# Rescheduling the hidden-activation hand-off between PE, ScalarE and VectorE in the SwiGLU block loop

A Trainium2 kernel in raw Bass, reviewed for correctness before it was run.

## The reference

~~~python
import math
import jax
import jax.numpy as jnp
from jax import lax
import numpy as np
D_MODEL = 2048
BATCH = 1
SEQ = 256
DEPTH = 2
N_MIXERS = 2
N_ATTN_LAYERS = (DEPTH + 1) // 2
N_CONV_LAYERS = DEPTH // 2
HEAD_DIM = 128
N_HEADS = D_MODEL // HEAD_DIM
N_KV_HEADS = 4
N_REP = N_HEADS // N_KV_HEADS
IDX_HEADS = 16
IDX_DIM = 64
TOPK_MAX = 256
Q_BLOCK = 128
CONV_WIDTH = 3
FFN_HIDDEN = int(math.ceil(8 * D_MODEL / 3 / 256) * 256)
ROPE_THETA = 10000.0
RMS_EPS = 1e-6
Q_COLS = N_HEADS * HEAD_DIM
KV_COLS = N_KV_HEADS * HEAD_DIM
QI_COLS = IDX_HEADS * IDX_DIM
ATTN_IN_COLS = Q_COLS + 2 * KV_COLS + QI_COLS + IDX_DIM + IDX_HEADS
ATTN_SPLITS = (Q_COLS, Q_COLS + KV_COLS, Q_COLS + 2 * KV_COLS,
               Q_COLS + 2 * KV_COLS + QI_COLS, Q_COLS + 2 * KV_COLS + QI_COLS + IDX_DIM)
kernel_name = "hybrid_dsa_shortconv_swiglu"
def _rmsnorm(x, g):
    xf = x.astype(jnp.float32)
    y = xf * lax.rsqrt(jnp.mean(xf * xf, axis=-1, keepdims=True) + RMS_EPS)
    return (y * g.astype(jnp.float32)).astype(x.dtype)
def _rope_tables(seq_len, dim):
    inv_freq = 1.0 / (ROPE_THETA ** (jnp.arange(0, dim, 2, dtype=jnp.float32) / dim))
    ang = jnp.arange(seq_len, dtype=jnp.float32)[:, None] * inv_freq[None, :]
    return jnp.cos(ang)[None, :, None, :], jnp.sin(ang)[None, :, None, :]
def _rope(x, cos, sin):
    xf = x.astype(jnp.float32)
    x1, x2 = jnp.split(xf, 2, axis=-1)
    out = jnp.concatenate([x1 * cos - x2 * sin, x2 * cos + x1 * sin], axis=-1)
    return out.astype(x.dtype)
def _dsa_mixer(h, w_in, q_norm, k_norm, w_out):
    B, S, _ = h.shape
    proj = h @ w_in
    q, k, v, qi, ki, wi = jnp.split(proj, ATTN_SPLITS, axis=-1)
    q = q.reshape(B, S, N_HEADS, HEAD_DIM)
    k = k.reshape(B, S, N_KV_HEADS, HEAD_DIM)
    v = v.reshape(B, S, N_KV_HEADS, HEAD_DIM)
    qi = qi.reshape(B, S, IDX_HEADS, IDX_DIM)
    ki = ki.reshape(B, S, 1, IDX_DIM)
    cos_h, sin_h = _rope_tables(S, HEAD_DIM)
    cos_i, sin_i = _rope_tables(S, IDX_DIM)
    q = _rope(_rmsnorm(q, q_norm), cos_h, sin_h)
    k = _rope(_rmsnorm(k, k_norm), cos_h, sin_h)
    qi = _rope(qi, cos_i, sin_i)
    ki = _rope(ki, cos_i, sin_i)[:, :, 0, :]
    wi = wi * (IDX_HEADS ** -0.5 * IDX_DIM ** -0.5)
    topk = min(TOPK_MAX, S // 4)
    key_pos = jnp.arange(S)
    batch_idx = jnp.arange(B)[:, None, None]
    scale = HEAD_DIM ** -0.5
    def block(qb):
        start = qb * Q_BLOCK
        tq = start + jnp.arange(Q_BLOCK)
        qi_b = lax.dynamic_slice_in_dim(qi, start, Q_BLOCK, axis=1)
        wi_b = lax.dynamic_slice_in_dim(wi, start, Q_BLOCK, axis=1)
        q_b = lax.dynamic_slice_in_dim(q, start, Q_BLOCK, axis=1)
        rel = jax.nn.relu(jnp.einsum('bqhd,bsd->bqhs', qi_b, ki).astype(jnp.float32))
        idx_score = jnp.einsum('bqhs,bqh->bqs', rel, wi_b.astype(jnp.float32))
        causal = key_pos[None, None, :] <= tq[None, :, None]
        idx_score = jnp.where(causal, idx_score, -jnp.inf)
        _, sel = lax.top_k(idx_score, topk)
        k_sel = k[batch_idx, sel]
        v_sel = v[batch_idx, sel]
        q_g = q_b.reshape(B, Q_BLOCK, N_KV_HEADS, N_REP, HEAD_DIM)
        logits = jnp.einsum('bqgrd,bqkgd->bqgrk', q_g, k_sel).astype(jnp.float32) * scale
        valid = (sel <= tq[None, :, None])[:, :, None, None, :]
        p = jax.nn.softmax(jnp.where(valid, logits, -jnp.inf), axis=-1).astype(v.dtype)
        o = jnp.einsum('bqgrk,bqkgd->bqgrd', p, v_sel)
        return o.reshape(B, Q_BLOCK, N_HEADS * HEAD_DIM)
    o = lax.map(block, jnp.arange(S // Q_BLOCK))
    o = jnp.transpose(o, (1, 0, 2, 3)).reshape(B, S, N_HEADS * HEAD_DIM)
    return o @ w_out
def _shortconv_mixer(h, w_in, conv_w, w_out):
    proj = h @ w_in
    b_gate, c_gate, u = jnp.split(proj, 3, axis=-1)
    z = c_gate * u
    zp = jnp.pad(z, ((0, 0), (CONV_WIDTH - 1, 0), (0, 0)))
    y = conv_w[0] * zp[:, :-2] + conv_w[1] * zp[:, 1:-1] + conv_w[2] * zp[:, 2:]
    return (b_gate * y) @ w_out
def _swiglu(h, w_gate, w_up, w_down):
    return (jax.nn.silu(h @ w_gate) * (h @ w_up)) @ w_down
def setup_inputs(seed: int = 0) -> dict:
    key = jax.random.key(seed)
    ks = jax.random.split(key, 16)
    f32 = jnp.float32
    def w(k, shape, fan_in):
        return jax.random.normal(k, shape, f32) * (fan_in ** -0.5)
    def gain(k, shape):
        return 1.0 + 0.02 * jax.random.normal(k, shape, f32)
    na, nc = N_ATTN_LAYERS, N_CONV_LAYERS
    return {
        "x": jax.random.normal(ks[0], (BATCH, SEQ, D_MODEL), f32),
        "attn_norm": gain(ks[1], (na, D_MODEL)),
        "attn_w_in": w(ks[2], (na, D_MODEL, ATTN_IN_COLS), D_MODEL),
        "attn_q_norm": gain(ks[3], (na, HEAD_DIM)),
        "attn_k_norm": gain(ks[4], (na, HEAD_DIM)),
        "attn_w_out": w(ks[5], (na, N_HEADS * HEAD_DIM, D_MODEL), N_HEADS * HEAD_DIM),
        "conv_norm": gain(ks[6], (nc, D_MODEL)),
        "conv_w_in": w(ks[7], (nc, D_MODEL, 3 * D_MODEL), D_MODEL),
        "conv_w": w(ks[8], (nc, CONV_WIDTH, D_MODEL), CONV_WIDTH),
        "conv_w_out": w(ks[9], (nc, D_MODEL, D_MODEL), D_MODEL),
        "ffn_norm": gain(ks[10], (DEPTH, D_MODEL)),
        "ffn_w_gate": w(ks[11], (DEPTH, D_MODEL, FFN_HIDDEN), D_MODEL),
        "ffn_w_up": w(ks[12], (DEPTH, D_MODEL, FFN_HIDDEN), D_MODEL),
        "ffn_w_down": w(ks[13], (DEPTH, FFN_HIDDEN, D_MODEL), FFN_HIDDEN),
    }
def reference(x, attn_norm, attn_w_in, attn_q_norm, attn_k_norm, attn_w_out,
              conv_norm, conv_w_in, conv_w, conv_w_out,
              ffn_norm, ffn_w_gate, ffn_w_up, ffn_w_down):
    for i in range(DEPTH):
        j = i // N_MIXERS
        if i % N_MIXERS == 0:
            x = x + _dsa_mixer(_rmsnorm(x, attn_norm[j]), attn_w_in[j], attn_q_norm[j],
                               attn_k_norm[j], attn_w_out[j])
        else:
            x = x + _shortconv_mixer(_rmsnorm(x, conv_norm[j]), conv_w_in[j], conv_w[j], conv_w_out[j])
        x = x + _swiglu(_rmsnorm(x, ffn_norm[i]), ffn_w_gate[i], ffn_w_up[i], ffn_w_down[i])
    return x
_drawn_inputs = setup_inputs
def setup_inputs(seed=0):
    import zlib
    import numpy as np
    out = dict(_drawn_inputs(seed))
    spreads = {}
    factors = {'attn_q_norm': 8.0, 'attn_k_norm': 8.0, 'conv_norm': 2.828, 'ffn_norm': 3.277}
    for name, (base, spread) in spreads.items():
        noise = np.random.default_rng([zlib.crc32(name.encode()), seed]).standard_normal(out[name].shape)
        drawn = base * np.exp(spread * noise) if base else spread * noise
        out[name] = jnp.asarray(drawn.astype(out[name].dtype))
    for name, factor in factors.items():
        out[name] = (out[name] * factor).astype(out[name].dtype)
    return out
~~~

## The kernel before

This version passed the check below.

Parts that the change does not touch are left out, as marked.

~~~python
from contextlib import ExitStack
import numpy as np
import concourse.bass as bass
from concourse import mybir
from concourse.alu_op_type import AluOpType as ALU
ACT = mybir.ActivationFunctionType
F32 = mybir.dt.float32
F32R = mybir.dt.float32r
AX_X = mybir.AxisListType.X
P = 128
TOK = 256
D = 2048
KT = D // P
HEADS, KV, REP, HD = 16, 4, 4, 128
IH, ID = 16, 64
F = 5632
FT = F // P
TOPK = 64
EPS = 1e-6
RING = 4
SLOT = 1024
WIDE, NARROW = 512, 256
COLS = ((0, 128), (128, 384))
FILL = -3.0e38
TAKEN = -3.3e38
DROP = -1.0e30
S_KI = 0
S_QI = S_KI + 4
S_QKV = S_QI + 4 * 4
S_AO = S_QKV + KV * 12
S_GU0 = S_AO + 4 * 8
S_DN0 = S_GU0 + (FT // 4) * 16
S_CV = S_DN0 + 4 * 22
S_CO = S_CV + 4 * 24
S_GU1 = S_CO + 4 * 8
S_DN1 = S_GU1 + (FT // 4) * 16
S_END = S_DN1 + 4 * 22
BLOCKS = FT // 4
def trunk(nc, x, attn_w_in, attn_w_out, conv_w_in, conv_w_out, w_gate, w_up, w_down,
          gains, head_gains, conv_taps, tables, mats, bounds, out):
    with ExitStack() as ctx:
        def sb(name, shape, dt=F32, stack=ctx):
            return stack.enter_context(nc.sbuf_tensor(name, shape, dt))
        def sem(name):
            return ctx.enter_context(nc.semaphore(name))
# ... lines 46 to 130 left out
        ps = ctx.enter_context(nc.psum_tensor("ps", [P, 8, 512], F32))
        COS_H, SIN_H, COS_I, SIN_I = (tab[:, i, :] for i in range(4))
        ps_heads = ps[:, 4:7, :].rearrange("p b c -> p (b c)")
        IDENT, MEAN_D = (mat[:, i, :] for i in range(2))
        MEAN_H, ROT_H, ROT_I, DUP, DUP_ROT = (mat_a[:, i, :] for i in range(5))
# ... lines 136 to 248 left out
        def heads(ap, a):
            return (ap[:, 0:512] if a == 0 else ap[:, 512:1536]).rearrange("p (h c) -> p h c", h=4)
        def merged(*steps):
            out = {}
            for part_steps in steps:
# ... lines 254 to 256 left out
        X_BANKS = (2, 6)
        STREAM_BANKS = ((0, 2), (2, 4), (0, 2))
        QI_BANKS = ((0, 2), (2, 4))
        START_WIDTHS = (4 * (ID + IH), SLOT)
        ROW_BANKS = ((2, 3), (0, 1))
        LATE_BANKS = ((0, 1), (2, 3))
        P1, P2, P3, P4, P5, P6, P7, P8 = 0, 2, 4, 3, 1, 6, 7, 5
        MIXED_PAIRS = (3, 6)
        MIXED_K = tuple(2 * kp for kp in MIXED_PAIRS)
        EVICTS = 8
        EVICT_NO = {P6: 1, P7: 2, P2: 4, P4: 5, P5: 6, P3: 7, P8: 8}
        TURN_BANK, B_BANK, FFN_TURN = 4, 6, 6
        INDEX_SLOTS = 16
# ... lines 270 to 341 left out
        def _(pe):
# ... lines 343 to 370 left out
            def stream_rows(n, banks, tiles, operand, ready=None, place=0, after=None, first_half=None):
                for s in range(tiles // 2):
                    pe.wait_ge(lo_done, n + s + 1)
                    slot = (place + s) % RING
                    for kk in range(2):
                        k = 2 * s + kk
                        if ready is not None:
                            ready(k)
                        cols = slice(kk * WIDE, (kk + 1) * WIDE)
                        for a in range(2):
# ... lines 381 to 385 left out
                            mm = pe.matmul(bank, lo, w_hi[:, slot, cols], start=False, stop=k == tiles - 1)
                            if first_half is not None and k == tiles - 1 and a == 0:
                                mm.then_inc(first_half, 1)
                    mm.then_inc(slot_used, 1)
# ... lines 390 to 410 left out
            def turn_x(j):
# ... lines 412 to 414 left out
                turn_rows(res[:, :, WIDE * j:WIDE * (j + 1)], X_BANKS[j % 2]).then_inc(res_turned, 1)
            def turn_res(q, j):
                pe.wait_ge(res_added, 4 * (q - 1) + j + 1)
                if j and q == 2:
                    pe.wait_ge(xs_ready, 4 * q + j)
                elif j:
                    pe.wait_ge(x_scaled, 16 * (q // 2) + 4 * j)
                elif q == 1:
                    pe.wait_ge(o_read, 2 * KV)
                elif q == 2:
                    pe.wait_ge(hidden_ready, BLOCKS)
                else:
                    pe.wait_ge(y_ready, 4)
# ... lines 428 to 522 left out
            def group(g, p, after_kv, after_q01, after_q23):
                n = S_QKV + 12 * g
                if p is None:
                    pe.wait_ge(qi_summed, 4)
                else:
                    pe.wait_ge(qkv_summed, 3 * g)
                stream(n, (0, 1), NARROW, KT, xs_tile, after=after_kv)
                if p is None:
                    pe.wait_ge(qi_summed, 5)
                stream(n + 4, (2, 3), NARROW, KT, xs_tile, after=after_q01)
                pe.wait_ge(qkv_summed, 3 * g + 1)
                stream(n + 8, (0, 1), NARROW, KT, xs_tile, after=after_q23)
                if p is None:
                    pe.wait_ge(rel_done, 4)
                else:
# ... lines 538 to 542 left out
                group(g, g - 1, {1: [lambda: turn_q23(g - 1), lambda: vars_q(g - 1)], 3: [lambda: logits(g - 1)]},
                      {}, {0: [lambda: turn_prob(g - 1)], 1: [lambda: outputs(g - 1)]})
            def ao_ready(k):
                if k in (0, KT - REP):
                    pe.wait_ge(o_read, 2 * KV if k else 2 * (KV - 1))
            last = KV - 1
            for j in range(4):
                if j < 2:
                    pe.wait_ge(qkv_summed, 3 * KV - 1 + j)
                else:
                    pe.wait_ge(res_added, j - 1)
                after = {0: [lambda: turn_q23(last), lambda: vars_q(last)], 1: [lambda: logits(last)],
                         4: [lambda: turn_prob(last), lambda: outputs(last)]}
                stream_rows(S_AO + 8 * j, ROW_BANKS[j % 2], KT, hs, None if j else ao_ready,
                            after={2: [lambda: turn_res(1, j - 1)]} if j else after)
            def turn_hidden(blocks):
                pe.wait_ge(hid_made, 2 * blocks + 2)
                turn_rows(act_rows, FFN_TURN).then_inc(hid_turned, 1)
            def product(bank, x_of, b_hi, b_lo, start, stop):
                hi, lo = x_of
                pe.matmul(ps[:, bank, :], hi, b_hi, start=start, stop=False)
                pe.matmul(ps[:, bank, :], hi, b_lo, start=False, stop=False)
                return pe.matmul(ps[:, bank, :], lo, b_hi, start=False, stop=stop)
            def x_half(k, a):
                return xs[:, k, a * P:(a + 1) * P], xs[:, k, TOK + a * P:TOK + (a + 1) * P]
            def x_mixed(s, form):
                return sx[:, s, form, 0:P], sx[:, s, form, P:TOK]
            def half_slot(slot, kk):
                cols = slice(kk * WIDE, (kk + 1) * WIDE)
                return w_hi[:, slot, cols], w_lo[:, slot, cols]
            def plain_pair(n, kp, bank_free):
                ends = kp == KT // 2 - 1
                for side, products in enumerate((((P2, lambda k: x_half(k, 0)), (P4, lambda k: x_half(k, 1))),
                                                 ((P3, lambda k: x_half(k, 0)), (P8, lambda k: x_half(k, 1))))):
                    slot = (2 * kp + side) % RING
                    pe.wait_ge(lo_done, n + 2 * kp + side + 1)
                    for bank, x_of in products:
                        if kp == 0:
                            bank_free(bank)
                        for kk in range(2):
                            mm = product(bank, x_of(2 * kp + kk), *half_slot(slot, kk),
                                         kp == 0 and kk == 0, ends and kk == 1)
                    mm.then_inc(slot_used, 1)
            def mixed_pair(n, kp, units, bank_free):
                s = MIXED_PAIRS.index(kp)
                first, last = s == 0, s == len(MIXED_PAIRS) - 1
                k1, k2 = 2 * kp, 2 * kp + 1
                g, u = 2 * kp % RING, (2 * kp + 1) % RING
                if first:
                    for bank in (P1, P5, P6, P7):
                        bank_free(bank)
                pe.wait_ge(lo_done, n + 2 * kp + 1)
                product(P1, x_half(k1, 0), *half_slot(g, 0), first, last)
                product(P2, x_half(k2, 0), *half_slot(g, 1), False, False).then_inc(slot_used, 1)
                pe.wait_ge(lo_done, n + 2 * kp + 2)
                product(P3, x_mixed(s, 2), *half_slot(u, 1), False, False)
                product(P5, x_mixed(s, 0), *half_slot(u, 0), first, last).then_inc(slot_used, 1)
                pe.wait_ge(t_ready, 2 * units + s + 1)
                product(P6, x_mixed(s, 1), t_hi[:, 1, :], t_lo[:, 1, :], first, last)
                product(P4, x_half(k2, 1), t_hi[:, 2, :], t_lo[:, 2, :], False, False)
                product(P7, x_mixed(s, 3), t_hi[:, 0, :], t_lo[:, 0, :], first, last).then_inc(t_used, 1)
            def ffn(layer, first, q):
                done = BLOCKS * layer
                def free_at_first(bank):
                    if bank in (P2, P4):
                        pe.wait_ge(res_added, 4 * q - 1)
                    elif bank in (P1, P5):
                        pe.wait_ge(res_added, 4 * q)
                    elif bank in (P6, P7):
                        pe.wait_ge(x_scaled, 16 * layer + 16)
                def body(i, first_time):
                    n = first + 16 * i
                    units = done + i
                    def free_later(bank):
                        if bank == P1:
                            pe.wait_ge(p1_taken, units)
                        else:
                            pe.wait_ge(evicted, EVICTS * (units - 1) + EVICT_NO[bank])
                        if bank in (P6, P7):
                            pe.wait_ge(hidden_ready, units)
                    bank_free = free_at_first if first_time else free_later
                    for kp in range(KT // 2):
                        if first_time and kp % 2 == 0:
                            pe.wait_ge(xs_ready, 4 * q + kp // 2 + 1)
                        if kp in MIXED_PAIRS:
                            mixed_pair(n, kp, units, bank_free)
                        else:
                            plain_pair(n, kp, bank_free)
                        if kp == 1:
                            if first_time:
                                turn_res(q, 3)
                            else:
                                turn_hidden(units - 1)
                body(0, True)
                with pe.Fori(1, BLOCKS) as i:
                    body(i, False)
            def hidden_wait(blocks):
                def ready(k):
                    if k in (0, FT - 4):
                        pe.wait_ge(hidden_ready, blocks if k else blocks - 1)
                return ready
            ffn(0, S_GU0, 1)
            for j in range(4):
                if j == 0:
                    pe.wait_ge(p1_taken, BLOCKS)
                    pe.wait_ge(evicted, EVICTS * (BLOCKS - 1) + EVICT_NO[P5])
                elif j == 1:
                    pe.wait_ge(evicted, EVICTS * (BLOCKS - 1) + EVICT_NO[P4])
                else:
                    pe.wait_ge(res_added, 4 + j - 1)
                stream_rows(S_DN0 + 22 * j, LATE_BANKS[j % 2], FT, hs, None if j else hidden_wait(BLOCKS), 22 * j,
                            {2: [(lambda: turn_res(2, j - 1)) if j else lambda: turn_hidden(BLOCKS - 1)]})
            def turn_z(i):
                pe.wait_ge(z_made, 2 * i + 2)
                if i:
                    pe.wait_ge(y_ready, i)
                else:
                    pe.wait_ge(xs_ready, 12)
                turn_rows(act_rows, TURN_BANK).then_inc(z_turned, 1)
            def turn_b(i):
                pe.wait_ge(b_taken, 2 * i + 2)
                pe.wait_ge(z_copied, i + 1)
                turn_rows(b_rows, TURN_BANK).then_inc(b_turned, 1)
            for i in range(4):
# ... lines 667 to 671 left out
                stream_rows(n, LATE_BANKS[0], KT, xs, None if i else xs_wait(2),
                            after={1: [lambda: turn_b(i - 1)]} if i else {2: [lambda: turn_res(2, 3)]})
                if i:
                    pe.wait_ge(z_made, 2 * i)
# ... lines 676 to 684 left out
            for j in range(4):
                if j == 0:
                    pe.wait_ge(z_made, 8)
                elif j == 1:
                    pe.wait_ge(c_taken, 8)
                else:
                    pe.wait_ge(res_added, 8 + j - 1)
                stream_rows(S_CO + 8 * j, ROW_BANKS[j % 2], KT, hs, None if j else y_wait,
                            after={2: [lambda: turn_res(3, j - 1)]} if j else {1: [lambda: turn_b(3)]})
            ffn(1, S_GU1, 3)
            for j in range(4):
                if j == 0:
                    pe.wait_ge(p1_taken, 2 * BLOCKS)
                    pe.wait_ge(evicted, EVICTS * (2 * BLOCKS - 1) + EVICT_NO[P5])
                elif j == 1:
                    pe.wait_ge(evicted, EVICTS * (2 * BLOCKS - 1) + EVICT_NO[P4])
                else:
                    pe.wait_ge(out_ready, j - 1)
                stream_rows(S_DN1 + 22 * j, LATE_BANKS[j % 2], FT, hs, None if j else hidden_wait(2 * BLOCKS), 22 * j,
                            None if j else {2: [lambda: turn_hidden(2 * BLOCKS - 1)]},
                            half_made if j == 3 else None)
        @block.scalar
        def _(act):
            def split(first, slots, per_loop=0, i=0, at=0, after_first=None):
                for j in range(at, at + slots):
                    n = first + per_loop * i + j
                    if after_first is not None:
                        act.wait_ge(t_first, after_first)
                    act.wait_ge(loaded[j % RING], 16 * ((first + j) // RING + 1) + 16 * (per_loop // RING) * i)
# ... lines 714 to 736 left out
            def forms_high(q, j):
                done = 4 * (q // 2) + j
                act.wait_ge(res_turned, 4 * q + j + 1)
                act.wait_ge(mixed_step, 4 * (2 * (q // 2) + j // 2))
                act.wait_ge(xs_ready, 4 * q + j)
                for m in range(4):
                    k = 4 * j + m
                    nc.scalar.activation(scaled[:, m, :], ps[:, FFN_TURN + m // 2, TOK * (m % 2):TOK * (m % 2 + 1)],
                                         ACT.Copy, scale=gain[:, q, k:k + 1]).then_inc(x_scaled, 1)
                act.wait_ge(x_scaled, 4 * done + 4)
                nc.scalar.activation(xs[:, 4 * j:4 * j + 4, 0:TOK], scaled[:, :, :], ACT.Copy).then_inc(x_hi, 1)
            def mixed_x_high(q, j):
                act.wait_ge(mixed_step, 4 * (2 * (q // 2) + j // 2 + 1))
                nc.scalar.activation(sx[:, j // 2, :, 0:P], mixed, ACT.Copy).then_inc(mixed_hi, 1)
            def take_root(q):
                act.wait_ge(ss_summed, q)
                nc.scalar.activation(root[:, q, :], ssum[:, q, :], ACT.Sqrt, bias=eps[:, 0:1],
                                     scale=1.0 / D).then_inc(root_taken, 1)
            def steps_between(first, slots, steps, per_loop=0, i=0, at=0):
                for j in range(slots):
                    split(first, 1, per_loop, i, at + j)
                    for step in steps.get(j, ()):
                        step()
            act.dma_start(gain.ap(), gains).then_inc(in_gain, 16)
# ... lines 761 to 794 left out
            def qkv_halves(g, u):
                if u == 0 and isinstance(g, int):
                    act.wait_ge(qi_summed, 5)
                else:
# ... lines 799 to 809 left out
            def gain_q(g, u):
                act.wait_ge(qkv_scaled, 3 * g + 2 + u)
                if u == 0 and isinstance(g, int):
                    act.wait_ge(qi_ready, 4)
                elif not isinstance(g, int) or g:
                    act.wait_ge(q_cos, g)
                    act.wait_ge(q_var, g)
# ... lines 817 to 850 left out
            def head_steps(p, at):
                steps = ([lambda: qkv_halves(p, 2)], [lambda: root_k(p), lambda: gain_q(p, 1), lambda: values(p)],
                         [lambda: root_q(p)], [lambda: exps(p)], [lambda: copy_pt(p)])
                return merged(*({slot: some} for slot, some in zip(at, steps)))
            def group(g, steps):
                for j in range(12):
                    if j < RING:
                        act.wait_ge(v_loaded[j], 16 * g + 16)
                    split(S_QKV, 1, 12, g, j)
                    for step in steps.get(j, ()):
                        step()
            index_steps = {6: [ki_halves, lambda: stat(0)], 7: [lambda: qi_halves(0)], 9: [weights_of_heads],
                           11: [lambda: qi_halves(1)], 12: [lambda: relu(0)], 15: [lambda: qi_halves(2)]}
            steps_between(S_QI, INDEX_SLOTS - 4, {at - 4: some for at, some in index_steps.items()}, at=4)
            group(0, merged({0: [lambda: relu(1)], 3: [lambda: qi_halves(3)], 4: [lambda: relu(2)]},
                            kv_q01_steps(0), {7: [lambda: relu(3)]}))
            with act.Fori(1, KV) as g:
                group(g, merged(head_steps(g - 1, (1, 3, 5, 8, 11)), kv_q01_steps(g), {11: [lambda: out_high(g - 1)]}))
            last_head_steps = merged(head_steps(KV - 1, (1, 1, 2, 5, 7)), {7: [lambda: out_high(KV - 1)]})
            def norm_steps(q, j):
                if q == 2:
                    steps = {4: [lambda: res_square(q, j)], 6: [lambda: res_high(q, j)]}
                else:
                    steps = {4: [lambda: res_square(q, j)], 6: [lambda: forms_high(q, j)]}
                    if j % 2:
                        steps = merged(steps, {7 if j < 3 else 8: [lambda: mixed_x_high(q, j)]})
                return steps if j < 3 else merged(steps, {9: [lambda: take_root(q)]})
            def take_p1(units, n):
                act.wait_ge(slot_used, n + 2 * MIXED_PAIRS[-1] + 1)
                act.wait_ge(t_ready, 2 * units + 2)
                nc.scalar.activation(gate_rows[:, 0, :], ps[:, P1, :], ACT.Copy).then_inc(p1_taken, 1)
            def silu(units, q):
                for a in range(2):
                    act.wait_ge(evicted, EVICTS * units + EVICT_NO[P2] + a)
                    nc.scalar.activation(gate_rows[:, a, :], gate_rows[:, a, :], ACT.Silu,
                                         scale=rs[:, q, a:a + 1]).then_inc(silu_done, 1)
            def hidden_high(units, fb):
                act.wait_ge(hid_turned, units + 1)
                nc.scalar.activation(hs[:, bass.ds(4 * fb, 4), 0:TOK],
                                     ps[:, FFN_TURN:FFN_TURN + 2, :].rearrange("p b (m t) -> p (b m) t", m=2),
                                     ACT.Copy).then_inc(hidden_hi, 1)
            def mixed_high(count):
                act.wait_ge(t_step, 3 * count + 3)
                nc.scalar.activation(t_hi[:, :, :], t_raw[:, :, :], ACT.Copy).then_inc(t_high, 1)
            def ffn(layer, first, q):
                done = BLOCKS * layer
                def unit_steps(i):
                    n = first + 16 * i
                    return {0: [lambda: take_p1(done + i, n)], 2: [lambda: silu(done + i, q)],
                            5: [lambda: hidden_high(done + i, i)]}
                def unit(i, steps):
                    for j in range(16):
                        s = MIXED_PAIRS.index(j // 2) if j // 2 in MIXED_PAIRS else None
                        count = None if s is None else 2 * (done + i) + s
                        split(first, 1, 16, i, j, None if s is None or j % 2 == 0 else count + 1)
                        if s is not None and j % 2:
                            mixed_high(count)
                        for step in steps.get(j, ()):
                            step()
                unit(0, merged(norm_steps(q, 3), {10: [lambda: act.wait_ge(rs_ready, q)]}))
                with act.Fori(1, BLOCKS) as i:
                    unit(i, unit_steps(i - 1))
                return unit_steps(BLOCKS - 1)
            def project(first, q, tiles, before):
                slots = tiles // 2
                for j in range(4):
                    steps_between(first, slots, norm_steps(q, j - 1) if j else before, at=slots * j)
            def c_take(i):
                act.wait_ge(slot_used, S_CV + 24 * i + 8)
                if i:
                    act.wait_ge(z_made, 2 * i)
                for a in range(2):
                    nc.scalar.activation(gate_rows[:, a, :], ps[:, LATE_BANKS[0][a], :], ACT.Copy,
                                         scale=rs[:, 2, a:a + 1]).then_inc(c_taken, 1)
            def b_take(i):
                act.wait_ge(slot_used, S_CV + 24 * i + 24)
                if i:
                    act.wait_ge(b_turned, i)
                for a in range(2):
                    nc.scalar.activation(b_rows[:, a, :], ps[:, B_BANK + a, :], ACT.Copy,
# ... lines 931 to 943 left out
            def conv():
                for i in range(4):
                    before = b_steps(i - 1) if i else merged(norm_steps(2, 3), {10: [lambda: act.wait_ge(rs_ready, 2)]})
                    steps_between(S_CV, 24, merged(before, {11: [lambda: c_take(i)], 21: [lambda: z_copy(i)]}), at=24 * i)
                return b_steps(3)
            project(S_AO, 1, KT, last_head_steps)
# ... lines 950 to 957 left out
        def _(dve):
            tt = nc.vector.tensor_tensor
            def split(first, slots, per_loop=0, i=0, at=0):
                for j in range(at, at + slots):
# ... lines 962 to 964 left out
                    tt(w_lo[:, p, :], stage[:, p, :], f32(w_hi[:, p, :]), ALU.subtract).then_inc(lo_done, 1)
            def steps_between(first, slots, steps, per_loop=0, i=0, at=0):
                for j in range(slots):
                    split(first, 1, per_loop, i, at + j)
                    for step in steps.get(j, ()):
                        step()
            def stat_sum_step(no):
# ... lines 972 to 993 left out
            def mix_x(q, j):
                if j == 3:
                    dve.wait_ge(t_ready, 2 * BLOCKS * (q // 2) + 1)
                m1 = MIXED_K[j // 2] % 4
                step = 4 * (2 * (q // 2) + j // 2)
# ... lines 999 to 1020 left out
            def norm_steps(q, j, n_done):
                if q == 2:
                    steps = {3: [lambda: res_add(q, j, n_done)], 6: [lambda: res_low(q, j)]}
                else:
                    steps = {3: [lambda: res_add(q, j, n_done)], 6: [lambda: forms_low(q, j)]}
                    if j % 2:
                        at = 6 if j < 3 else 8
                        steps = merged(steps, {at: [lambda: mix_x(q, j)], at + 1: [lambda: mixed_x_low(q, j)]})
                if j < 3:
                    return steps
                return merged(steps, {8: [lambda: ss_sum(q)], 10: [lambda: rs_step(q)]})
            def project(first, q, tiles, before):
                slots = tiles // 2
# ... lines 1034 to 1111 left out
            def qkv_sum(g, u):
                b0, b1 = STREAM_BANKS[u]
                two = raw[:, 2 * u:2 * u + 2, :]
                dve.wait_ge(qkv_cross, 3 * g + u + 1)
                if not isinstance(g, int) or g:
                    if u == 0:
                        dve.wait_ge(v_made, g)
# ... lines 1119 to 1171 left out
            def head_steps(p, at):
                steps = ([lambda: qkv_sum(p, 2)], [lambda: rope_k(p), lambda: sin_q(p, 0)],
                         [lambda: sin_q(p, 1), lambda: rope_q(p)], [lambda: logit(p)], [lambda: normalise(p)],
                         [lambda: out_low(p)])
                return merged(*({slot: some} for slot, some in zip(at, steps)))
            index_steps = {5: [lambda: stat_sum_step(0)], 6: [ki_sum, lambda: rstd_step(0), ki_scale],
                           7: [lambda: qi_sum(0)], 9: [ki_rope],
                           10: [lambda: qi_rope(0)], 11: [lambda: qi_sum(1)], 12: [lambda: add_scores(0)],
                           14: [lambda: qi_rope(1)], 15: [lambda: qi_sum(2)]}
            steps_between(S_QI, INDEX_SLOTS - 4, {at - 4: some for at, some in index_steps.items()}, at=4)
            steps_between(S_QKV, 12, merged(
                kv_q01_steps(0),
                {0: [lambda: add_scores(1)], 2: [lambda: qi_rope(2)], 3: [lambda: qi_sum(3)],
# ... lines 1185 to 1187 left out
                 11: [lambda: top_rounds((3,))]}))
            steps_between(S_QKV + 12, 12, merged(
                kv_q01_steps(1), head_steps(0, (1, 3, 5, 6, 8, 11)),
                {2: [lambda: top_rounds((4, 5))], 4: [lambda: top_rounds((6,))],
                 5: [lambda: top_rounds((7,)), make_mask]}))
            with dve.Fori(2, KV) as g:
                steps_between(S_QKV, 12, merged(kv_q01_steps(g), head_steps(g - 1, (1, 3, 5, 6, 8, 11))), 12, g)
            last_head_steps = head_steps(KV - 1, (1, 1, 1, 5, 5, 7))
            def add_in(dst, bank, src, count):
                tt(dst, ps[:, bank, :], src, ALU.add).then_inc(evicted, 1)
                dve.wait_ge(evicted, count)
            def take_mixed(units):
                dve.wait_ge(t_used, 2 * units + 2)
                dve.wait_ge(p1_taken, units + 1)
                at = EVICTS * units
                add_in(act_rows[:, 0, :], P6, gate_rows[:, 0, :], at + 1)
                add_in(act_rows[:, 1, :], P7, act_rows[:, 0, :], at + 2)
                add_in(act_rows[:, 0, :], P5, act_rows[:, 0, :], at + 3)
            def take_gate(units, n):
                dve.wait_ge(slot_used, n + KT - 1)
                at = EVICTS * units
                add_in(gate_rows[:, 0, :], P2, gate_rows[:, 0, :], at + 4)
                add_in(gate_rows[:, 1, :], P4, act_rows[:, 1, :], at + 5)
                add_in(act_rows[:, 1, :], P5, act_rows[:, 1, :], at + 6)
            def take_up(units, n):
                dve.wait_ge(slot_used, n + KT)
                at = EVICTS * units
                add_in(act_rows[:, 0, :], P3, act_rows[:, 0, :], at + 7)
                add_in(act_rows[:, 1, :], P8, act_rows[:, 1, :], at + 8)
            def hid(units, q):
                for a in range(2):
                    dve.wait_ge(silu_done, 2 * units + a + 1)
                    nc.vector.scalar_tensor_tensor(act_rows[:, a, :], act_rows[:, a, :], rs[:, q, a:a + 1],
                                                   gate_rows[:, a, :], ALU.mult, ALU.mult).then_inc(hid_made, 1)
            def hidden_low(units, fb):
                dve.wait_ge(hidden_hi, units + 1)
                tiles = bass.ds(4 * fb, 4)
                tt(hs[:, tiles, TOK:], ps[:, FFN_TURN:FFN_TURN + 2, :].rearrange("p b (m t) -> p (b m) t", m=2),
                   f32(hs[:, tiles, 0:TOK]), ALU.subtract).then_inc(hidden_ready, 1)
            def mix_weights(first, i, j, count):
                for jj in (j, j + 1):
                    dve.wait_ge(loaded[jj % RING], 16 * ((first + jj) // RING + 1) + 64 * i)
                if not isinstance(count, int) or count:
                    dve.wait_ge(t_used, count)
                b11, b21 = (stage[:, j % RING, k * WIDE:(k + 1) * WIDE] for k in range(2))
                b12, b22 = (stage[:, (j + 1) % RING, k * WIDE:(k + 1) * WIDE] for k in range(2))
                t3, t2, t4 = (t_raw[:, form, :] for form in range(3))
                tt(t3, b22, b12, ALU.subtract).then_inc(t_step, 1)
                tt(b12, b12, b11, ALU.subtract).then_inc(t_first, 1)
                dve.wait_ge(t_first, count + 1)
                tt(t2, b22, b12, ALU.subtract).then_inc(t_step, 1)
                dve.wait_ge(t_step, 3 * count + 2)
                tt(t4, b21, t2, ALU.subtract).then_inc(t_step, 1)
            def mixed_low(count):
                dve.wait_ge(t_high, count + 1)
                tt(t_lo[:, :, :], t_raw[:, :, :], f32(t_hi[:, :, :]), ALU.subtract).then_inc(t_ready, 1)
            def ffn(layer, first, q, before):
                done = BLOCKS * layer
                def unit_steps(i):
                    n = first + 16 * i
                    return {0: [lambda: take_mixed(done + i)], 1: [lambda: take_gate(done + i, n)],
                            2: [lambda: take_up(done + i, n)], 3: [lambda: hid(done + i, q)],
                            5: [lambda: hidden_low(done + i, i)]}
                def unit(i, steps):
                    for j in range(16):
                        s = MIXED_PAIRS.index(j // 2) if j // 2 in MIXED_PAIRS else None
                        count = None if s is None else 2 * (done + i) + s
                        if s is not None and j % 2 == 0:
                            if isinstance(i, int) and s == 0:
                                dve.wait_ge(res_squared, 4 + 8 * q)
                            mix_weights(first, i, j, count)
                        split(first, 1, 16, i, j)
                        if s is not None and j % 2:
                            mixed_low(count)
                        for step in steps.get(j, ()):
                            step()
                unit(0, before)
                with dve.Fori(1, BLOCKS) as i:
                    unit(i, unit_steps(i - 1))
                return unit_steps(BLOCKS - 1)
            def z_mult(i):
                dve.wait_ge(slot_used, S_CV + 24 * i + 16)
                dve.wait_ge(c_taken, 2 * i + 2)
                if i:
                    dve.wait_ge(z_turned, i)
                for a in range(2):
                    nc.vector.scalar_tensor_tensor(act_rows[:, a, :], ps[:, LATE_BANKS[1][a], :], rs[:, 2, a:a + 1],
                                                   gate_rows[:, a, :], ALU.mult, ALU.mult).then_inc(z_made, 1)
            def conv_taps(i, t):
                dve.wait_ge(z_copied, i + 1)
                if i == 0 and t == 0:
                    dve.wait_ge(zeros_set, 1)
                for m in range(4):
                    tap = taps[:, t, 4 * i + m:4 * i + m + 1]
                    src = z[:, m, t:t + TOK]
                    if t == 0:
                        ins = nc.vector.tensor_scalar(ytap[:, m, :], src, tap, None, ALU.mult)
                    else:
                        dve.wait_ge(tap_step, 12 * i + 4 * t + m - 3)
                        ins = nc.vector.scalar_tensor_tensor(ytap[:, m, :], src, tap, ytap[:, m, :],
                                                             ALU.mult, ALU.add)
                    ins.then_inc(tap_step, 1)
            def conv_gate(i):
                dve.wait_ge(b_turned, i + 1)
                dve.wait_ge(tap_step, 12 * i + 12)
                if i:
                    dve.wait_ge(y_hi, i)
                tt(y_full[:, :, :], ytap[:, :, :],
                   ps[:, TURN_BANK:TURN_BANK + 2, :].rearrange("p b (m t) -> p (b m) t", m=2),
                   ALU.mult).then_inc(y_done, 1)
# ... lines 1298 to 1305 left out
            def conv(before):
                before = merged(before, {3: [set_zeros]})
                for i in range(4):
                    steps_between(S_CV, 24, merged(before, {19: [lambda: z_mult(i)], 22: [lambda: conv_taps(i, 0)],
                                                            23: [lambda: conv_taps(i, 1)]}), at=24 * i)
                    before = b_steps(i)
# ... lines 1312 to 1318 left out
            def out_add(j, halves=slice(0, 2)):
                if j < 3:
                    dve.wait_ge(slot_used, S_DN1 + 22 * (j + 1))
                elif halves.start == 0:
                    dve.wait_ge(half_made, 1)
                else:
# ... lines 1325 to 1333 left out
        def _(pool):
# ... lines 1335 to 1337 left out
            def cos_products(g):
                pool.wait_ge(k_gained, g + 1)
                if not isinstance(g, int):
                    pool.wait_ge(s_made, 2 * g)
                nc.gpsimd.tensor_tensor(kr[:, :], k_gn[:, :], COS_H, ALU.mult).then_inc(k_cos, 1)
# ... lines 1343 to 1378 left out
def kernel(x, attn_norm, attn_w_in, attn_q_norm, attn_k_norm, attn_w_out, conv_norm, conv_w_in, conv_w,
# ... lines 1380 to 1399 left out
    args = [nc.dram_tensor(k, v.shape, mybir.dt.from_np(v.dtype), kind="ExternalInput").ap() for k, v in arrays.items()]
    out = nc.dram_tensor("out", (TOK, D), F32, kind="ExternalOutput").ap()
# ... lines 1402 to 1405 left out
~~~

## The change

The change shortens the time the tensor engine waits for hidden activations at each FFN block boundary. VectorE empties the product banks P3 and P8 one slot earlier, and PE transposes the previous block's hidden rows between the two slots of pair 1 instead of after both. VectorE forms the weight sums of the first mixed pair before it takes the low part of the hidden tiles, so the sums overlap the transpose and ScalarE's high part. Arithmetic and semaphore totals are meant to stay the same.

~~~diff
--- before.py
+++ after.py
@@ -569,9 +569,9 @@
                 return sx[:, s, form, 0:P], sx[:, s, form, P:TOK]
             def half_slot(slot, kk):
                 cols = slice(kk * WIDE, (kk + 1) * WIDE)
                 return w_hi[:, slot, cols], w_lo[:, slot, cols]
-            def plain_pair(n, kp, bank_free):
+            def plain_pair(n, kp, bank_free, between=None):
                 ends = kp == KT // 2 - 1
                 for side, products in enumerate((((P2, lambda k: x_half(k, 0)), (P4, lambda k: x_half(k, 1))),
                                                  ((P3, lambda k: x_half(k, 0)), (P8, lambda k: x_half(k, 1))))):
                     slot = (2 * kp + side) % RING
@@ -582,8 +582,10 @@
                         for kk in range(2):
                             mm = product(bank, x_of(2 * kp + kk), *half_slot(slot, kk),
                                          kp == 0 and kk == 0, ends and kk == 1)
                     mm.then_inc(slot_used, 1)
+                    if side == 0 and between is not None:
+                        between()
             def mixed_pair(n, kp, units, bank_free):
                 s = MIXED_PAIRS.index(kp)
                 first, last = s == 0, s == len(MIXED_PAIRS) - 1
                 k1, k2 = 2 * kp, 2 * kp + 1
@@ -625,15 +627,13 @@
                         if first_time and kp % 2 == 0:
                             pe.wait_ge(xs_ready, 4 * q + kp // 2 + 1)
                         if kp in MIXED_PAIRS:
                             mixed_pair(n, kp, units, bank_free)
+                        elif kp == 1:
+                            plain_pair(n, kp, bank_free,
+                                       (lambda: turn_res(q, 3)) if first_time else lambda: turn_hidden(units - 1))
                         else:
                             plain_pair(n, kp, bank_free)
-                        if kp == 1:
-                            if first_time:
-                                turn_res(q, 3)
-                            else:
-                                turn_hidden(units - 1)
                 body(0, True)
                 with pe.Fori(1, BLOCKS) as i:
                     body(i, False)
             def hidden_wait(blocks):
@@ -896,9 +896,9 @@
                 done = BLOCKS * layer
                 def unit_steps(i):
                     n = first + 16 * i
                     return {0: [lambda: take_p1(done + i, n)], 2: [lambda: silu(done + i, q)],
-                            5: [lambda: hidden_high(done + i, i)]}
+                            6: [lambda: hidden_high(done + i, i)]}
                 def unit(i, steps):
                     for j in range(16):
                         s = MIXED_PAIRS.index(j // 2) if j // 2 in MIXED_PAIRS else None
                         count = None if s is None else 2 * (done + i) + s
@@ -1244,28 +1244,32 @@
             def ffn(layer, first, q, before):
                 done = BLOCKS * layer
                 def unit_steps(i):
                     n = first + 16 * i
-                    return {0: [lambda: take_mixed(done + i)], 1: [lambda: take_gate(done + i, n)],
-                            2: [lambda: take_up(done + i, n)], 3: [lambda: hid(done + i, q)],
-                            5: [lambda: hidden_low(done + i, i)]}
-                def unit(i, steps):
+                    return {0: [lambda: take_mixed(done + i)], 1: [lambda: take_gate(done + i, n), lambda: take_up(done + i, n)],
+                            3: [lambda: hid(done + i, q)]}
+                def unit(i, steps, after_sums=None):
                     for j in range(16):
                         s = MIXED_PAIRS.index(j // 2) if j // 2 in MIXED_PAIRS else None
                         count = None if s is None else 2 * (done + i) + s
                         if s is not None and j % 2 == 0:
                             if isinstance(i, int) and s == 0:
                                 dve.wait_ge(res_squared, 4 + 8 * q)
+                            if s == 0 and after_sums is not None:
+                                dve.wait_ge(hid_made, 2 * (done + i))
                             mix_weights(first, i, j, count)
+                            if s == 0 and after_sums is not None:
+                                after_sums()
                         split(first, 1, 16, i, j)
                         if s is not None and j % 2:
                             mixed_low(count)
                         for step in steps.get(j, ()):
                             step()
                 unit(0, before)
                 with dve.Fori(1, BLOCKS) as i:
-                    unit(i, unit_steps(i - 1))
-                return unit_steps(BLOCKS - 1)
+                    unit(i, unit_steps(i - 1), lambda: hidden_low(done + i - 1, i - 1))
+                last = BLOCKS - 1
+                return merged(unit_steps(last), {6: [lambda: hidden_low(done + last, last)]})
             def z_mult(i):
                 dve.wait_ge(slot_used, S_CV + 24 * i + 16)
                 dve.wait_ge(c_taken, 2 * i + 2)
                 if i:
~~~

## The check

The check is the build for the chip, then a run in the instruction-level simulator with its race detector on. The run must end, and the outputs must be finite and agree with the reference within bounds. The ways it can end:

A. it passes
B. a data race: two accesses to the same memory (SBUF, PSUM or DRAM) that nothing orders, a PSUM bank conflict among them
C. a semaphore race: a wait that different increments can meet, or an increment or clear that is not ordered with a wait and can change what the wait sees
D. deadlock or hang: instructions wait on each other for ever, whether the build finds the cycle, the simulator stops, or the run times out
E. NaN or inf turns up in an output or on the way
F. wrong values: finite, but they differ from the reference by more than the check allows
G. a read of memory that was never written or still holds another tile's data, or an access out of bounds
H. the build refuses the kernel: no space, an operand or instruction that the hardware rules do not allow, or a check of the builder such as low-precision accumulation
I. the chip stops the program with an error

## The review, before the run

**Deadlock, steady trip i ≥ 1 (`units = done + i`).**
- VectorE runs `take_mixed` after split 0, then `take_gate` and `take_up` after split 1. `take_up` waits for `slot_used` at `n + KT`, the previous unit's slot 15. PE needs only `lo_done` for that slot, which was already given.
- `hid` follows split 3. Assuming the usual ring rule in the elided `split`, slot 3 needs only the previous slot 15 released. The new position of `turn_hidden`, before slot 3 is consumed, therefore cannot starve `hid`.
- PE increments `slot_used` for slot 2 before `between()`. ScalarE's split 6 needs that release (n+3), so `hidden_high` at step 6 is reachable. It waits for `hid_turned`, which PE gives before slot 3.
- VectorE at j=6 waits for `hid_made`, runs `mix_weights` (giving `t_first`), then waits in `hidden_low` for `hidden_hi`. ScalarE gives `hidden_hi` before its split 7, the split that needs `t_first`. There is no cycle.
- PE at pair 3 waits for `hidden_ready` at `units`, which `hidden_low` gives before split 6.

**First trip.** `turn_res(q, 3)` now follows slot 2. It needs `res_added` 4q, from VectorE step 3, and `x_scaled` 16·(q//2)+12, from the preceding projection. ScalarE's `forms_high(q, 3)` at step 6 follows split 6, which needs only slot 2. This is safe.

**Last block.** The returned steps put `hidden_low` at 6, matching ScalarE's new 6. PE's `turn_hidden` still sits at entry 2 of the first down-projection stream. The tail tiles are guarded at `k == FT - 4`, long after slot 6.

**Counts.** `hid` adds two per block, so `hid_made >= 2 * (done + i)` is exactly the previous block's completion. At i=1 this is 2 in layer 0 and 2·BLOCKS+2 in layer 1. `hidden_low(done + i - 1, i - 1)` covers blocks 0 to BLOCKS-2, and the tail covers the last. That is one `hidden_ready` per block, as before. `evicted` keeps its order 1 to 8, so every `EVICT_NO` keeps its meaning.

**PSUM.** `turn_hidden` writes banks 6 and 7. P6 and P7 were read at evictions 1 and 2, and each eviction is waited for before `hid`. ScalarE and VectorE then read those banks through `hid_turned` and `hidden_hi`. PE overwrites them only after `hidden_ready`. The earlier `take_up` reads banks 4 and 5 while PE may write banks 2 and 3. PE waits for evictions 7 and 8 before banks 4 and 5. Open accumulation groups do not share banks 6 and 7.

**SBUF, the least trusted place.** `mix_weights` now precedes `hidden_low`, so it no longer follows PE's read of `act_rows`. It writes `t_raw`, whose allocation is elided.
- `take_p1` waits for `t_ready` before writing `gate_rows`, which suggests that `t_raw` and `gate_rows` share bytes.
- The last reader of `gate_rows` is `hid`, and the new `hid_made` wait covers it.
- If `t_raw` also covered `act_rows`, PE's transpose would race, because `hid_made` would not be enough.
- The visible waits do not show such sharing. The deliberate choice of `hid_made` fits `gate_rows` alone.

**Other buffers.** The in-place change of `b12` is still ordered by `loaded`, by `t_first` for ScalarE, and by the split order. `act_rows` is next written by `take_mixed` after `t_used`, which PE gives after the transpose. The `hs` tiles have the same writers and readers.

**Build and numerics.** `merged` is in the enclosing scope, and the lambdas run within their own trip. Shapes and dtypes are unchanged. The sums keep their order, so results should match the previous version bit for bit.

Chances: A 80%, B 8%, C 2%, D 5%, E 0.5%, F 2%, G 1%, H 1%, I 0.5%.

Forecast: A.

## The result

The version passed the check. It also gave the right result on a Trainium2 chip.

## An earlier try

An earlier version of this change failed with a data race:

~~~text
RaceCondition: Single-core race (core 0)
WRITE(t_raw) without proper synchronization with prior op READ(gated) which is DVE instruction #401, but this WRITE is only synchronized with DVE instructions through #400.
Prior Instruction I-11183 : DVE TensorScalarPtr wait:S[silu_done]>=R[DVE_tmp_11180] out=[dt.float32@total_set:[[1024, 128], [1, 512]]] in=[dt.float32@total_set:[[1024, 128], [1, 512]], dt.float32@rs_set+2:[[8, 128], [1, 1]], dt.float32@gated_set:[[1024, 128], [1, 512]]] op0=AluOpType.mult reverse0=False op1=AluOpType.mult reverse1=False apply_transpose=False is_tensor_scalar_addr=False is_scalar_tensor_tensor=True is_tensor_tensor_scan=False negate_second_output=False  update:S[hid_made]++1
Current Instruction I-11203 : DVE TensorTensor wait:S[t_used]>=R[DVE_tmp_11200] out=[dt.float32@t_raw_set:[[1536, 128], [1, 512]]] in=[dt.float32@stage_set+3584:[[4096, 128], [1, 512]], dt.float32@stage_set+3072:[[4096, 128], [1, 512]]] op=AluOpType.subtract  update:S[t_step]++1
Prior Instruction Traceback:
  File
~~~

From that version to this one:

~~~diff
--- before.py
+++ after.py
@@ -1248,18 +1248,20 @@
                     return {0: [lambda: take_mixed(done + i)], 1: [lambda: take_gate(done + i, n), lambda: take_up(done + i, n)],
                             3: [lambda: hid(done + i, q)]}
                 def unit(i, steps, after_sums=None):
                     for j in range(16):
                         s = MIXED_PAIRS.index(j // 2) if j // 2 in MIXED_PAIRS else None
                         count = None if s is None else 2 * (done + i) + s
                         if s is not None and j % 2 == 0:
                             if isinstance(i, int) and s == 0:
                                 dve.wait_ge(res_squared, 4 + 8 * q)
+                            if s == 0 and after_sums is not None:
+                                dve.wait_ge(hid_made, 2 * (done + i))
                             mix_weights(first, i, j, count)
                             if s == 0 and after_sums is not None:
                                 after_sums()
                         split(first, 1, 16, i, j)
                         if s is not None and j % 2:
                             mixed_low(count)
                         for step in steps.get(j, ()):
                             step()
                 unit(0, before)
~~~

## Which parts matter

Each of these was run through the same check:

- the change without its part at lines 586 to 586 (from `def mixed_pair(n, kp, units, bank_free):`) of the kernel before: deadlocked ("DeadlockException: Deadlock detected! / simulate(): machine quiescent with 17 timeline(s) still parked — deadlock: /   core 0 I-11016: parked on SemWait { wait: SyncWait { sync_type: semaphore, id: 124, ant_name: Some("x_hi"), wait_mode: sem_ge_imm, wait_value: Some(4), wait_reg: None }, receive_overhead_ns: 7 }")
- the change without its part at lines 1258 to 1267 (from `mix_weights(first, i, j, count)`) of the kernel before: failed with a data race ("RaceCondition: Single-core race (core 0) / WRITE(t_raw) without proper synchronization with prior op READ(gated) which is DVE instruction #401, but this WRITE is only synchronized with DVE instructions through #400. / Prior Instruction I-11183 : DVE TensorScalarPtr wait:S[silu_done]>=R[DVE_tmp_11180] out=[dt.float32@total_set:[[1024, 128], [1, 512]]] in=[dt.float32@total_set:[[1024, 128], [1, 512]], dt.float32@rs_set+2:[[8, 128], [1, 1]], dt.float32@gated_set:[[1024, 128], [1, 512]]] op0=AluOpType.mult reverse0=False op1=AluOpType.mult reverse1=False app")

## Why

**The sums of the first mixed pair against `hid`.** In the version before, VectorE ran `hidden_low` at step 5, before `mix_weights` at j=6. Its wait on `hidden_hi` closed a chain: `hidden_high` waits on `hid_turned`, and `turn_hidden` waits on `hid_made`. So by j=6 both multiplies of `hid` were complete, without a VectorE wait that named them.

The change runs `mix_weights` first and `hidden_low` second, which removes that chain. In front of `tt(t3, b22, b12, ALU.subtract)`, `mix_weights` itself waits on `loaded` for its two slots and then at `dve.wait_ge(t_used, count)`. These say that the weights have arrived and that PE is done with the old weight sums; neither names `hid`.

The earlier try failed there, with a WRITE of `t_raw` against a READ of `gated`. The prior instruction waits on `silu_done` and updates `hid_made`, so it is `hid`, and its `gated_set` operand stands where `gate_rows[:, a, :]` does. The scalar `rs_set+2` fits q=1, a=0. The tool could report a conflict between two names only if `t_raw` and `gate_rows` share bytes. "Through #400" ends one instruction short of it. In the visible order that instruction is the subtract of split 3, which comes after the last `add_in`; the `loaded` wait for slot 7, in the same ring slot, would cover it if the load waits for split 3 (those lines are left out).

The repair is `dve.wait_ge(hid_made, 2 * (done + i))`. `hid` adds two per block, and done+i blocks precede trip i. The value is 2 at i=1 in layer 0 and 24 at i=1 in layer 1 (BLOCKS is 11). It therefore covers both multiplies. A value one lower would leave the second multiply uncovered by this wait (not run).

The diff from the earlier try adds only this wait, so that pair isolates it. The run without lines 1258 to 1267 gives the same race. That part also holds the `after_sums()` call and the tail's `hidden_low`, so it is a less pure test.

**The turn between slots 2 and 3.** PE issues `between()` after slot 2's `slot_used` increment and before slot 3's products. `turn_hidden(units - 1)` waits for `hid_made` at 2·units, and VectorE gives that after split 3. By the ring of four, split 3 needs the previous block's slot 15 released, not this block's slot 3. Had `hid` moved to step 6, VectorE would wait at j=6 for its own later instruction (not run).

Without the part at line 586 nothing calls `between()`, so `turn_res(q, 3)` never runs. `forms_high(q, 3)` then lacks `res_turned` at 4q+4, and `x_hi` cannot reach 4, the value in the deadlock message. This shows that the call is needed; it does not test its place.

**ScalarE and VectorE at j=6 and 7.** VectorE gives `t_first` inside `mix_weights`, then waits for `hidden_hi`. ScalarE gives `hidden_hi` after split 6 and waits for this `t_first` at split 7. Each increment stands ahead of the wait that could close a cycle.

**PSUM banks 6 and 7.** P6 and P7 leave at evictions 1 and 2, before `hid` and so before the turn. VectorE reads the turned rows after ScalarE, through `hidden_hi`, and PE writes again only at `hidden_ready`.

**The earlier `take_up`.** It waits for `slot_used` at n+KT, all from the previous block. Evictions keep their order 1 to 8, so `EVICT_NO` still holds.

**Not settled.** No run moves `hidden_high`, `take_up` or the place of the turn alone. Those arguments rest on the code and on the full version's pass. The ring waits inside `split` are left out.

## On a chip

This version also gave the right result on a Trainium2 chip, so agreement there is not open for that run; one good run does not prove ordering at every timing, and whether the new order saves time is not shown. On why the added wait matters beyond the simulator, the Trainium skill's VectorE page reports stale same-engine reads on trn2 when no semaphore stands between two consecutive VectorE instructions, and that one VectorE instruction in between removes them. It measures read after write, not the write after read here, and here other VectorE instructions stand between, so it does not show that the earlier try would go wrong on a chip.

## The review in hindsight

The forecast was right, and its least trusted place was the one the earlier try failed on. The deciding step was reading `take_p1`'s wait for `t_ready` before its write of `gate_rows` as a sign that `t_raw` and `gate_rows` share bytes, then naming `hid` as the last reader and checking that 2·(done+i) covers both of its multiplies. The race message confirms that sharing.

One link was weak. "The deliberate choice of `hid_made` fits `gate_rows` alone" takes the choice of wait as evidence that the wait is enough. The visible lines do not exclude `t_raw` also covering `act_rows`: the old order, through `hidden_hi`, would have covered both. That allocation is left out, so the code shown could not close the point; the clean pass of the race detector did. The 8% left on a data race was a fair price for it.

## What to carry to other kernels

When a step that waits is moved behind other work on the same engine, list everything its wait ordered through other engines, and see that each access that now runs earlier and relied on that order is covered by another wait or, against its own engine's instructions, an explicit drain. Here the lost chain was `hidden_hi` to `hid_turned` to `hid_made`, and the access it guarded was a write into bytes shared under another name. Program order on VectorE did not satisfy the race detector: the write needed a semaphore wait even against an earlier instruction of the same engine.
